# A change to a kernel

A Trainium2 kernel in raw Bass. Each change is traced through the code before it is run; then its result is given, and at the end why.

## The inputs

From the reference program:

~~~python
D_MODEL = 1024
BATCH = 1
SEQ = 2048
DEPTH = 2
BLOCK = 128
MLA_HEADS = 6
MLA_Q_RANK = 192
MLA_KV_RANK = 128
MLA_NOPE = 64
MLA_ROPE = 32
MLA_V = 64
DIFF_HEADS = 4
DIFF_QK = 32
DIFF_V = 64
SWA_HEADS = 6
SWA_KV_HEADS = 2
SWA_DIM = 64
WINDOW = 128
W_MLA = MLA_HEADS * MLA_V
W_DIFF = DIFF_HEADS * DIFF_V
W_SWA = SWA_HEADS * SWA_DIM
D_MIX = W_MLA + W_DIFF + W_SWA
IN_SIZES = (MLA_Q_RANK, MLA_KV_RANK, MLA_ROPE,
            DIFF_HEADS * 2 * DIFF_QK, DIFF_HEADS * 2 * DIFF_QK, W_DIFF,
            W_SWA, SWA_KV_HEADS * SWA_DIM, SWA_KV_HEADS * SWA_DIM,
            D_MIX)
D_IN = sum(IN_SIZES)
REL_BUCKETS = 32
REL_MAX_DIST = 128
BIAS_HEADS = DIFF_HEADS + SWA_HEADS
ROPE_THETA = 10000.0
DEEPNORM_ALPHA = (2 * DEPTH) ** 0.25
DEEPNORM_BETA = (8 * DEPTH) ** -0.25
kernel_name = "hymba_style_mla_diff_swa_encoder"
_drawn_inputs = setup_inputs
def setup_inputs(seed: int = 0) -> dict:
    key = jax.random.key(seed)
    ks = jax.random.split(key, 14)
    f32 = jnp.float32
    nrm = lambda k, shape, sc: jax.random.normal(k, shape, f32) * sc
    return {
        "x": nrm(ks[0], (BATCH, SEQ, D_MODEL), 1.0),
        "w_in": nrm(ks[1], (DEPTH, D_MODEL, D_IN), D_MODEL ** -0.5),
        "mla_q_norm": 1.0 + nrm(ks[2], (DEPTH, MLA_Q_RANK), 0.02),
        "mla_kv_norm": 1.0 + nrm(ks[3], (DEPTH, MLA_KV_RANK), 0.02),
        "mla_w_uq": nrm(ks[4], (DEPTH, MLA_Q_RANK, MLA_HEADS * (MLA_NOPE + MLA_ROPE)), MLA_Q_RANK ** -0.5),
        "mla_w_ukv": nrm(ks[5], (DEPTH, MLA_KV_RANK, MLA_HEADS * (MLA_NOPE + MLA_V)), MLA_KV_RANK ** -0.5),
        "diff_lambda": nrm(ks[6], (DEPTH, 4, DIFF_QK), 0.1),
        "diff_subln": 1.0 + nrm(ks[7], (DEPTH, DIFF_V), 0.02),
        "swa_sink": nrm(ks[8], (DEPTH, SWA_HEADS), 0.5),
        "rel_bias": nrm(ks[9], (REL_BUCKETS, BIAS_HEADS), 0.3),
        "w_out": nrm(ks[10], (DEPTH, D_MIX, D_MODEL), DEEPNORM_BETA * D_MIX ** -0.5),
        "ln_g": 1.0 + nrm(ks[11], (DEPTH, D_MODEL), 0.02),
        "ln_b": nrm(ks[12], (DEPTH, D_MODEL), 0.02),
    }
def setup_inputs(seed=0):
    import zlib
    import numpy as np
    out = dict(_drawn_inputs(seed))
    spreads = {}
    factors = {'mla_q_norm': 8.0,
     'mla_kv_norm': 8.0,
     'mla_w_uq': 3.834,
     'mla_w_ukv': 3.647,
     'diff_lambda': 8.0,
     'diff_subln': 8.0,
     'swa_sink': 64.0,
     'rel_bias': 4.791}
    for name, (base, spread) in spreads.items():
        noise = np.random.default_rng([zlib.crc32(name.encode()), seed]).standard_normal(out[name].shape)
        drawn = base * np.exp(spread * noise) if base else spread * noise
        out[name] = __import__('jax').numpy.asarray(drawn.astype(out[name].dtype))
    for name, factor in factors.items():
        out[name] = (out[name] * factor).astype(out[name].dtype)
    return out
~~~

## The kernel

This version passes the check below. Parts that the changes do not touch are left out, as marked.

~~~python
import math
from contextlib import ExitStack
import numpy as np
import concourse.bass as bass
from concourse import mybir
ALU = mybir.AluOpType
ACT = mybir.ActivationFunctionType
F32 = mybir.dt.float32
F32R = mybir.dt.float32r
AX = mybir.AxisListType
ds = bass.ds
DEPTH = 2
SEQ = 2048
D = 1024
P = 128
KD = D // P
NB = SEQ // P
CH = 512
NCH = SEQ // CH
MLA_HEADS, Q_RANK, KV_RANK, NOPE, ROPE, DV = 6, 192, 128, 64, 32, 64
DIFF_HEADS, DIFF_QK = 4, 32
SWA_HEADS, SWA_KV, SWA_DIM, WINDOW = 6, 2, 64, 128
GRP = SWA_HEADS // SWA_KV
D_MIX = (MLA_HEADS + DIFF_HEADS + SWA_HEADS) * DV
REL_BUCKETS, REL_MAX_DIST = 32, 128
# ... lines 26 to 32 left out
N_RAW, N_SPLIT = 8, 8
N_TILES = N_RAW + N_SPLIT
V_HEADS = MLA_HEADS + DIFF_HEADS + SWA_KV
REL_W = 4 * P - 1
# ... lines 37 to 41 left out
O_ROWS, SUMS = 4, 4
def lam_init(layer):
    return 0.8 - 0.6 * math.exp(-0.3 * layer)
def build(nc, x, w_in, w_lat, w_val, q_norm, kv_norm, w_uq, w_uk, w_uv, lam_vecs, subln, sink, rel_bias,
          w_out, ln_g, ln_b, c_ident, c_rope, c_rope_tok, c_onehot, c_window, c_sides, c_blocks, c_rows,
          c_scales, c_pairs, out):
    dram = lambda name, shape: nc.dram_tensor(name, shape, F32).ap()
    rel_d = dram("rel_d", (BIAS_HEADS, REL_W))
    skew_d = dram("skew_d", (BIAS_HEADS, P * REL_W))
    band_d = dram("band_d", (DIFF_HEADS, 2, P, 3 * P))
    band_f_d = dram("band_f_d", (SWA_HEADS, P, 3 * P))
    side_d = dram("side_d", (DIFF_HEADS, 32, SEQ))
    block_d = dram("block_d", (32, SEQ))
    raw_d = dram("raw_d", (N_RAW, P, SEQ))
    split_d = dram("split_d", (2, N_SPLIT * P, SEQ))
# ... lines 57 to 59 left out
    v_d = dram("v_d", (V_HEADS, P, NB, DV))
    o_d = dram("o_d", (D_MIX, SEQ))
    x1_d = dram("x1_d", (SEQ, D))
    with ExitStack() as top:
        ident = top.enter_context(nc.sbuf_tensor("ident", [P, P], F32))
        ident_r = top.enter_context(nc.sbuf_tensor("ident_r", [P, P], F32R))
        ones = top.enter_context(nc.sbuf_tensor("ones", [P, P], F32))
        psum = top.enter_context(nc.psum_tensor("psum", [P, 8, 512], F32))
        totals = top.enter_context(nc.sbuf_tensor("totals", [P, 2, NB, DIFF_HEADS], F32))
        shared = (nc, top, ident, ident_r, ones, psum)
        y_late = nc.alloc_semaphore("y_late")
        tiles = carried_tiles(nc, top)
        over, handed = top.enter_context(ExitStack()), None
        for layer in range(DEPTH):
            src = x if layer == 0 else x1_d
            dst = out if layer == DEPTH - 1 else x1_d
            tables = (rel_bias, c_onehot, c_window, c_sides, c_blocks, c_rows, c_scales,
                      rel_d, skew_d, band_f_d) if layer == 0 else None
            with ExitStack() as ahead:
                carry = tiles, carried_semaphores(nc, layer, ahead)
                input_projection(shared, layer, carry, handed, y_late, c_ident, src, w_in, w_lat, w_val, q_norm, kv_norm, w_uq, w_uk,
                                 w_uv, c_rope, c_rope_tok, raw_d, split_d, mq_d, mk_d, kr_d, v_d)
# ... lines 82 to 90 stand in the diff
def stage(shared, name):
    nc = shared[0]
    ctx = ExitStack()
    used = []
    def sem(n):
        used.append(nc.alloc_semaphore(f"{name}_{n}"))
        return used[-1]
# ... lines 98 to 101 left out
    sb = lambda n, shape, dt=F32: ctx.enter_context(nc.sbuf_tensor(f"{name}_{n}", shape, dt))
    two = lambda n: [sem(f"{n}{b}") for b in range(2)]
    return ctx, sb, sem, two
def carried_tiles(nc, top):
    sb = lambda n, shape, dt=F32: top.enter_context(nc.sbuf_tensor(f"carry_{n}", shape, dt))
    GROUP = 3 * P
    weights = sb("weights", [P, 4 * KD * GROUP], F32R)
    firsts = sb("firsts", [P, 4 * SEQ], F32R)
# ... lines 110 to 116 left out
    return {
# ... lines 118 to 121 left out
        "band_odd": weights[:, 4 * SEQ:4 * SEQ + 6 * P].rearrange("p (a n) -> p a n", a=2),
        "x_lo": firsts[:, :].rearrange("p (k n) -> p k n", n=SEQ // 2),
        "q_op": maps(firsts, 0), "k_op": maps(firsts, 1),
        "x_rows": rows[:, 0:NB * DV], "v_op": rows[:, 0:NB * DV].rearrange("p (b d) -> p b d", d=DV),
# ... lines 126 to 128 left out
        "keys": part(firsts, 0, 2 * SEQ).rearrange("p (h n) -> p h n", n=SEQ),
        "keys_lo": part(firsts, 1, 2 * SEQ).rearrange("p (h n) -> p h n", n=SEQ),
        "w_hi": weights[:, 0:KD * D].rearrange("p (k n) -> p k n", n=D),
        "z_hi": weights[:, KD * D:KD * D + 4 * KD * P].rearrange("p (b k n) -> p b k n", b=2, n=2 * P),
        "w_lo": firsts[:, :].rearrange("p (k n) -> p k n", n=D),
        "uq_hi": ups[:, :].rearrange("p (b n) -> p b n", b=2),
        "band": ups[:, 0:6 * P].rearrange("p (a n) -> p a n", a=2),
        "m_rows": ups[0:SEQ // 2 // P, 6 * P:8 * P].rearrange("p (b n) -> p b n", b=2),
        "vecs": sb("vecs", [P, 4, DIFF_QK]),
        "sinks": sb("sinks", [P, SWA_HEADS]),
        "first_band": rows[:, NB * DV:NB * DV + 4 * 2 * P].rearrange("p (h n) -> p h n", h=4),
        "row_max": sb("row_max", [P, 2, SEQ // 2 // P, NCH]),
        "neg_max": sb("neg_max", [P, 2, SEQ // 2 // P]),
    }
# ... lines 143 to 148 stand in the diff
        nc.clear_and_free_semaphores(list(sems.values()))
        nc.all_engine_barrier()
    ahead.callback(clear)
    return sems
def load_latent_leads(sp, h, q_a, k_a, loaded, mq_d, mk_d, kr_d):
    inc = lambda dst, src: sp.dma_start(dst.bitcast(F32), src).then_inc(loaded, 16)
# ... lines 155 to 170 left out
def input_projection(shared, layer, carry, handed, y_late, c_ident, x, w_in, w_lat, w_val, q_norm, kv_norm, w_uq, w_uk, w_uv, c_rope, c_rope_tok,
                     raw_d, split_d, mq_d, mk_d, kr_d, v_d):
    nc, top, ident, ident_r, ones, psum = shared
    ctx, sb, sem, two = stage(shared, f"in{layer}")
# ... lines 175 to 181 left out
    WSLOTS, SLOTS = 2, 3
# ... lines 183 to 223 left out
    carry, carry_sems = carry
    x_lo, x_rows, wl_hi, wl_lo, wv_hi, wv_lo, rot_a, rot_b, uq_hi = (
        carry[n] for n in ("x_lo", "x_rows", "wl_hi", "wl_lo", "wv_hi", "wv_lo", "rot_a", "rot_b", "uq_hi"))
    q_a, k_a, q_b, k_b, q_rest, k_rest, row_max, neg_max, m_rows = (
        carry[n] for n in ("q_a", "k_a", "q_b", "k_b", "q_rest", "k_rest", "row_max", "neg_max", "m_rows"))
    a_loaded, s_loaded, m_loaded, rest_loaded, ones_in_place, swept, maxed, negated, m_turned, m_copied = (
        carry_sems[n] for n in ("a_loaded", "s_loaded", "m_loaded", "rest_loaded", "ones_set", "swept", "maxed",
                                "negated", "m_turned", "m_copied"))
    with ctx:
# ... lines 233 to 257 left out
        GROUPS = [(wl_hi, wl_lo, w_lat, 0, 0), (wl_hi, wl_lo, w_lat, 1, 1), (wv_hi, wv_lo, w_val, 0, 2),
# ... lines 259 to 311 left out
        with nc.Block() as block:
            @block.sync
            def _(sp):
# ... lines 315 to 363 left out
                def store_tile(g):
# ... lines 365 to 373 left out
                    sp.dma_start(split_d[0, rows, at], out[:, s, :]).then_inc(out_stored[s], 16)
                    sp.wait_ge(tile_lo, split_count(g))
                    s = slot_of["low", g]
                    sp.dma_start(split_d[1, rows, at], out[:, s, :]).then_inc(out_stored[s], 16)
# ... lines 378 to 619 left out
            def _(act):
# ... lines 621 to 675 left out
                for hf in range(2):
# ... lines 677 to 711 left out
                    for t in range(N_TILES):
# ... lines 713 to 717 left out
                        if hf == 1 and t == SWEPT_AT:
# ... lines 719 to 721 left out
                            for a in range(2):
                                row = a * NOPE + ROPE
# ... lines 724 to 861 left out
def load_diff_head(sp, h, q_op, k_op, v_op, band, loaded, v_loaded, split_d, v_d, band_d, side_d, block_d):
    inc = lambda dst, src: sp.dma_start(dst.bitcast(F32), src).then_inc(loaded, 16)
    for m in range(2):
        row = h * (2 * DIFF_QK) + m * DIFF_QK
# ... lines 866 to 875 left out
def latent_attention(shared, layer, tables, carry, lam_vecs, split_d, band_d, side_d, block_d,
                     mq_d, mk_d, kr_d, v_d, o_d):
    nc, top, ident, ident_r, ones, psum = shared
    ctx, sb, sem, two = stage(shared, f"mla{layer}")
    K, H = NOPE + ROPE, MLA_HEADS
    HALF = SEQ // 2
    UNITS, STEPS = 2 * H, 2 * H * NB
    QB = HALF // P
    LEAD, LAG, RING = 4, 2, 6
    S0, A0, PV, AUX = 0, 4, 6, 7
# ... lines 886 to 888 left out
    carry, carry_sems = carry
    o_out, q_rest, k_rest, row_max, neg_max, m_rows = (
        carry[n] for n in ("o_out", "q_rest", "k_rest", "row_max", "neg_max", "m_rows"))
    o_stored = [carry_sems[f"o_stored{b}"] for b in range(2)]
    swept, maxed, negated, m_turned, m_copied = (
        carry_sems[n] for n in ("swept", "maxed", "negated", "m_turned", "m_copied"))
    with ctx:
        q_a, k_a, q_b, k_b = ([carry[n], sb(n, [P, SEQ], F32R)] for n in ("q_a", "k_a", "q_b", "k_b"))
        v_op = sb("v_op", [P, 2, NB, DV])
# ... lines 898 to 902 left out
        scored, exped, pool_added, pv_done, pv_copied, z_psum, o_ready = (
# ... lines 904 to 934 left out
        with nc.Block() as block:
            @block.sync
            def _(sp):
# ... lines 938 to 961 left out
                if tables:
# ... lines 963 to 969 left out
                    for h in range(BIAS_HEADS):
                        row = skew_d[h, P - 1:P - 1 + P * (REL_W - 1)].rearrange("(p n) -> p n", p=P)
                        sp.dma_start(tiles[:, h, :], row[:, 0:3 * P]).then_inc(toeplitz, 16)
                for u in range(UNITS):
# ... lines 974 to 977 left out
                    if tables and u == 4:
# ... lines 979 to 984 left out
                        sp.wait_ge(tiles_lo_ready, DIFF_HEADS)
                        sp.dma_start(band_d[:, 1].rearrange("h p n -> p h n"), tiles[:, 0:DIFF_HEADS, :]
                                     ).then_inc(t_stored, 16)
                    if u == LAST - 3:
                        if tables:
                            sp.wait_ge(t_stored, 16 * 3)
                            for b in range(2):
                                sp.wait_ge(side_stored[b], 16 * (DIFF_HEADS + 1))
                        load_diff_head(sp, 0, carry["q_op"], carry["k_op"], carry["v_op"], carry["band"],
                                       carry_sems["loaded"], carry_sems["v_loaded"], split_d, v_d, band_d, side_d, block_d)
                        sp.dma_start(carry["vecs"][:, :, :], lam_vecs[layer:layer + 1].rearrange("o a n -> o (a n)")
                                     .partition_broadcast(P)).then_inc(carry_sems["lam_loaded"], 16)
            @block.tensor
            def _(pe):
# ... lines 999 to 1008 left out
                def turn_max(u):
                    pe.wait_ge(negated, u + 1)
                    if u >= 2:
                        pe.wait_ge(o_ready, PIECES * (u - 1))
# ... lines 1013 to 1029 left out
                def rest(s):
                    u, kb = s // NB, s % NB
                    h, c = u // 2, u % 2
                    if kb == 0:
                        pe.wait_ge(m_loaded[u % 2], 32 * (u // 2 + 1))
                        if s == 0:
                            pe.wait_ge(carry_sems["ones_set"], 2)
                            pe.wait_ge(carry_sems["rest_loaded"], 32)
# ... lines 1038 to 1042 left out
                def product(s):
# ... lines 1044 to 1054 left out
                    last.then_inc(pv_done, 1)
                def total(u):
# ... lines 1057 to 1059 left out
                    if u >= 1:
                        pe.wait_ge(o_ready, PIECES * u)
# ... lines 1062 to 1090 left out
            def _(act):
                def shift(u):
                    act.wait_ge(m_turned, u + 1)
                    nc.scalar.activation(m_rows[:, u % 2, :], psum[0:QB, AUX, 0:P], ACT.Copy).then_inc(m_copied, 1)
                    act.wait_ge(m_copied, u + 1)
                    h, c = u // 2, u % 2
                    for a in range(2):
                        row = a * NOPE + ROPE
# ... lines 1099 to 1101 left out
                def raw_out(u):
                    act.wait_ge(pv_done, NB * (u + 1))
                    if u >= 2:
                        act.wait_ge(o_ready, PIECES * (u - 1))
                    nc.scalar.activation(o_raw[:, u % 2, :], psum[:, PV, :], ACT.Copy).then_inc(pv_copied, 1)
                for s in range(STEPS + LAG + 1):
# ... lines 1108 to 1110 left out
                    if s < STEPS:
                        act.wait_ge(scored, s + 1)
                        if s >= RING:
                            old = s - RING
                            act.wait_ge(pv_done, old + 1)
# ... lines 1116 to 1127 left out
                    if tables and NB <= s < NB + 4 * DIFF_HEADS + 4 and s % 2 == 0:
# ... lines 1129 to 1134 left out
                        nc.scalar.activation(side[:, n % 2, :].rearrange("p (b n) -> p b n", n=P),
                                             src[:, n % 2 * QB:(n % 2 + 1) * QB].unsqueeze(2).broadcast_to([32, QB, P]),
                                             ACT.Copy).then_inc(side_ready, 1)
# ... lines 1138 to 1140 left out
            def _(pool):
                done = 0
                for u in range(UNITS):
# ... lines 1144 to 1147 left out
                    for n, kb in enumerate(range(1, NB)):
# ... lines 1149 to 1153 left out
                        nc.gpsimd.tensor_tensor(acc, start, probs[:, s % RING, mine], ALU.add).then_inc(pool_added, 1)
# ... lines 1155 to 1166 left out
            def _(dve):
# ... lines 1168 to 1178 left out
                def divide(u, piece):
                    at = slice(piece * CH // PIECES, (piece + 1) * CH // PIECES)
                    if piece == 0:
                        dve.wait_ge(z_psum, u + 1)
                        dve.wait_ge(pv_copied, u + 1)
                        if u >= 2:
                            dve.wait_ge(o_stored[u % 2], 32 * (u // 2))
                    nc.vector.reciprocal(psum[:, AUX, at], psum[:, AUX, at]).then_inc(inverted, 1)
                    dve.wait_ge(inverted, PIECES * u + piece + 1)
                    nc.vector.tensor_tensor(o_out[:, u % 2, at], o_raw[:, u % 2, at], psum[:, AUX, at], ALU.mult
                                            ).then_inc(o_ready, 1)
                def divide_last():
                    dve.wait_ge(z_psum, UNITS)
                    dve.wait_ge(pv_copied, UNITS)
                    dve.wait_ge(o_stored[LAST % 2], 32 * (LAST // 2))
                    nc.vector.reciprocal(psum[:, AUX, :], psum[:, AUX, :]).then_inc(inverted, 1)
                    dve.wait_ge(inverted, PIECES * LAST + 1)
                    nc.vector.tensor_tensor(o_out[:, LAST % 2, :], o_raw[:, LAST % 2, :], psum[:, AUX, :], ALU.mult
                                            ).then_inc(o_ready, PIECES)
                def add_last(kb):
# ... lines 1199 to 1207 left out
                    nc.vector.tensor_tensor(acc, start, probs[:, s % RING, CH:HALF], ALU.add).then_inc(dve_added, 1)
                for s in range(STEPS + DRAIN + 2):
# ... lines 1210 to 1223 left out
                    if tables and s == T_AT + 1:
                        dve.wait_ge(t_loaded, 16 * 9)
                        for h in range(DIFF_HEADS):
# ... lines 1227 to 1229 left out
                            nc.vector.scalar_tensor_tensor(far_acc[:, h, :], sides[:, 1, :], far[0:32, 1, h:h + 1],
                                                           far_acc[:, h, :], ALU.mult, ALU.add).then_inc(chain, 1)
                        dve.wait_ge(chain, 2 * DIFF_HEADS)
                        nc.vector.tensor_copy(far_hi[:, :, :], far_acc[:, :, :]).then_inc(chain, 1)
                        dve.wait_ge(chain, 2 * DIFF_HEADS + 1)
                        nc.vector.tensor_scalar(far_acc[:, :, :], far_acc[:, :, :], rows[:, 0:1], None, ALU.mult
                                                ).then_inc(chain, 1)
                        dve.wait_ge(chain, 2 * DIFF_HEADS + 2)
                        nc.vector.scalar_tensor_tensor(side_b[:, :, :], far_hi[:, :, :], rows[:, 1:2], far_acc[:, :, :],
                                                       ALU.mult, ALU.add).then_inc(by_block, 1)
                    if tables and s == 2 * NB:
                        dve.wait_ge(toeplitz, 16 * BIAS_HEADS)
                        for h in range(DIFF_HEADS):
                            for n, side_of in enumerate((slice(0, P), slice(2 * P, 3 * P))):
                                nc.vector.tensor_scalar(tiles[:, h, side_of], tiles[:, h, side_of], far[:, n, h:h + 1],
                                                        None, ALU.subtract).then_inc(centred, 1)
                        dve.wait_ge(centred, 2 * DIFF_HEADS)
# ... lines 1247 to 1253 stand in the diff
    UNITS, GROUPS = H * NB, H * NB // 2
    HALF = SEQ // 2
    SLOTS, TURN, PV = 3, 6, 7
    FILL = 2 * (SLOTS + 1)
    DEEP, DEEP1 = 4, 3
# ... lines 1259 to 1276 stand in the diff
        row_max = sb("row_max", [P, 2, 2])
        part_shift = sb("part_shift", [P, 2, 2])
        shift = sb("shift", [P, 2, 2])
        part = sb("part", [P, DEEP1])
        late = sb("late", [P, UNITS - LATE])
        row_sum = sb("row_sum", [P, 2, 2, 2])
        inv1 = sb("inv1", [P, 2])
# ... lines 1284 to 1295 stand in the diff
        def turn_bank(n, c):
            return 0 if n >= LATE and c % 2 else TURN
        def slot_of(i):
            return i % (SLOTS + 1) if i < FILL else (i - FILL) % SLOTS
        def banks(n, m, half):
            slot = slot_of(4 * n + 2 * m + half)
            return psum[:, 2 * slot:2 * slot + 2, :]
        with nc.Block() as block:
            @block.sync
            def _(sp):
                def load(h):
                    b = h % 2
                    load_diff_head(sp, h, q_op[b], k_op[b], v_op[b], band[b], loaded[b], v_loaded[b], split_d, v_d,
                                   band_d, side_d, block_d)
# ... lines 1310 to 1316 stand in the diff
                    if h + 2 < H:
                        load(h + 2)
                    if h == H - 2:
                        for b in range(2):
                            sp.wait_ge(carry_sems[f"o_stored{b}"], 16 * 2 * MLA_HEADS)
                        sp.dma_start(carry["first_band"][:, :, :], band_f_d[0:4, :, P:3 * P].rearrange("h p n -> p h n")
                                     ).then_inc(carry_sems["first_band"], 16)
                        sp.dma_start(carry["sinks"][:, :], sink[layer:layer + 1, :].partition_broadcast(P)
                                     ).then_inc(carry_sems["first_sinks"], 16)
                        for part in range(2):
                            rows = slice((T_SK - T_DQ) * P, (T_SK - T_DQ) * P + SWA_KV * SWA_DIM)
                            src = split_d[part, rows, :].rearrange("(g d) n -> d g n", d=SWA_DIM)
                            if part == 0:
                                for r in range(2):
                                    sp.dma_start(carry["keys"][r * SWA_DIM:(r + 1) * SWA_DIM].bitcast(F32), src
                                                 ).then_inc(carry_sems["keys_loaded"], 16)
                            else:
                                sp.dma_start(carry["keys_lo"][0:SWA_DIM].bitcast(F32), src
                                             ).then_inc(carry_sems["keys_loaded"], 16)
                            rows = slice((T_SQ - T_DQ) * P, (T_SQ - T_DQ) * P + SWA_HEADS * SWA_DIM)
                            sp.dma_start(carry["queries"][part * SWA_DIM:(part + 1) * SWA_DIM, NCH - 1].bitcast(F32),
                                         split_d[part, rows, 0:CH].rearrange("(h d) n -> d h n", d=SWA_DIM)
                                         ).then_inc(carry_sems["q_loaded"], 16)
                for b in range(2):
                    sp.wait_ge(carry_sems[f"o_stored{b}"], 16 * 2 * MLA_HEADS)
# ... lines 1342 to 1346 left out
            def _(pe):
# ... lines 1348 to 1370 left out
                def turns(n, c):
                    if not 0 <= n < UNITS:
                        return
                    if n < LATE:
                        pe.wait_ge(mixed, 2 * n + c // 2 + 1)
                    elif c < 2:
                        pe.wait_ge(dve_mixed, n - LATE + 1)
                    else:
                        pe.wait_ge(mixed, 2 * LATE + n - LATE + 1)
                    if n < LATE or (n, c) == (LATE, 0):
                        if n or c:
                            pe.wait_ge(*copies(n - (c == 0), (c - 1) % 4))
                        else:
                            pe.wait_ge(exped, FILL)
                    elif (n, c) == (LATE, 1):
                        pe.wait_ge(exped, 4 * UNITS)
                    else:
                        pe.wait_ge(*copies(n - (c < 2), (c - 2) % 4))
                    for k in range(4):
                        kb = 4 * c + k
                        last = nc.tensor.transpose(psum[:, turn_bank(n, c), k * P:(k + 1) * P],
                                                   probs[:, n % DEEP, kb * P:(kb + 1) * P], ident[:, :])
                    last.then_inc(turn_done, 1)
                def products(n, place):
                    g = (n - 4) // 2
                    if not 0 <= g < GROUPS:
                        return
                    b, chunk = g // (NB // 2) % 2, 2 * ((n - 4) % 2) + place
                    if chunk == 0 and g >= 1:
                        pe.wait_ge(o_ready, g)
                    pe.wait_ge(*copies(2 * g + 1, chunk))
                    for kb in range(4 * chunk, 4 * chunk + 4):
                        e = kb % 2
                        last = nc.tensor.matmul(psum[e * DV:(e + 1) * DV, PV, 0:2 * P], v_op[b][:, kb, :],
                                                turned[:, g % 2, kb, :], start=(kb < 2), stop=(kb >= NB - 2))
                    if chunk == 3:
                        last.then_inc(pv_done, 1)
                for n in range(UNITS + DRAIN + 2):
# ... lines 1409 to 1426 stand in the diff
            @block.scalar
            def _(act):
                def exp(n, m, half):
                    if m == 0:
                        act.wait_ge(shifted, 2 * n + 1)
                        bias = shift[:, n % 2, 0:1]
                        if n >= DEEP:
                            act.wait_ge(turn_done, 4 * (n - DEEP + 1))
                    else:
                        if half == 0:
# ... lines 1437 to 1441 left out
                        if n >= DEEP1:
                            act.wait_ge(mixed, 2 * (n - DEEP1 + 1))
# ... lines 1444 to 1446 left out
                    nc.scalar.activation(dst[:, half * HALF:(half + 1) * HALF].rearrange("p (a n) -> p a n", n=CH),
                                         banks(n, m, half), ACT.Exp, bias=bias,
                                         accum_out=row_sum[:, n % 2, m, half:half + 1]).then_inc(exped, 1)
                def parts(n):
                    act.wait_ge(shifted, 2 * n + 2)
                    nc.scalar.activation(part[:, n % DEEP1:n % DEEP1 + 1], part_shift[:, n % 2, 0:1], ACT.Exp,
                                         bias=shift[:, n % 2, 1:2], scale=-1.0).then_inc(parted, 1)
                def scale(n):
                    act.wait_ge(ratio_ready, n + 1)
                    first = probs1[:, n % DEEP1, HALF:HALF + CH]
                    nc.scalar.activation(first, first, ACT.Copy, scale=ratio[:, n % 2:n % 2 + 1]).then_inc(act_scaled, 1)
                def copy(n, c):
                    if not 0 <= n < UNITS:
                        return
                    act.wait_ge(turn_done, 4 * n + c + 1)
                    if n >= 4:
# ... lines 1463 to 1497 stand in the diff
                    for k, half in enumerate((0, 1) if n < LATE else (1,)):
                        at = slice(half * HALF, (half + 1) * HALF)
                        second = probs1[:, n % DEEP1, at]
                        factor = part[:, n % DEEP1:n % DEEP1 + 1] if half == 0 else 1.0
                        mine = second if half == 0 else probs1[:, n % DEEP1, HALF + CH:SEQ]
# ... lines 1503 to 1508 stand in the diff
                                                ).then_inc(mixed, 1)
                pool.wait_ge(o_ready, (H - 1) * (NB // 2))
                pool.wait_ge(mixed, LATE + UNITS)
                nc.gpsimd.memset(carry["keys_lo"][SWA_DIM:P].bitcast(F32), 0.0).then_inc(carry_sems["zeroed"], 1)
            @block.vector
            def _(dve):
                def maximum(n, m, half):
                    dve.wait_ge(scored, 4 * n + 2 * m + half + 1)
                    if m == 0:
                        nc.vector.tensor_reduce(row_max[:, n % 2, half:half + 1], banks(n, m, half), AX.XY, ALU.max
# ... lines 1519 to 1522 left out
                    nc.vector.tensor_reduce(part_shift[:, n % 2, half:half + 1], banks(n, m, half), AX.XY, ALU.max,
                                            negate=True).then_inc(maxed, 1)
                def to_shift(n, m):
                    dve.wait_ge(maxed, 4 * n + 2 * m + 2)
                    if n >= 2 and m == 0:
                        dve.wait_ge(exped, 4 * (n - 2) + 2)
                    elif n >= 2:
                        dve.wait_ge(parted, n - 1)
                    if m == 0:
                        nc.vector.tensor_scalar(shift[:, n % 2, 0:1], row_max[:, n % 2, 0:1], row_max[:, n % 2, 1:2], -1.0,
                                                ALU.max, ALU.mult).then_inc(shifted, 1)
                    else:
                        nc.vector.tensor_scalar(shift[:, n % 2, 1:2], part_shift[:, n % 2, 0:1],
                                                part_shift[:, n % 2, 1:2], None, ALU.min).then_inc(shifted, 1)
                def ratios(n):
# ... lines 1538 to 1541 left out
                    nc.vector.tensor_scalar(totals[:, 0, qb, h:h + 1], row_sum[:, n % 2, 0, 0:1], row_sum[:, n % 2, 0, 1:2],
                                            None, ALU.add).then_inc(summed, 1)
# ... lines 1544 to 1549 left out
                    nc.vector.reciprocal(inv1[:, n % 2:n % 2 + 1], totals[:, 1, qb, h:h + 1]).then_inc(inverted, 1)
                    dve.wait_ge(inverted, n + 1)
                    if n >= 2:
                        dve.wait_ge(times_ratio, 2 * (n - 1))
# ... lines 1554 to 1557 left out
                def copy(n, c):
                    if not 0 <= n < UNITS:
                        return
                    dve.wait_ge(turn_done, 4 * n + c + 1)
                    if n >= 4:
                        dve.wait_ge(pv_done, n // 2 - 1)
                    dst, src = copy_args(n, c)
                    nc.vector.tensor_copy(dst, src).then_inc(dve_copied, 1)
                def mix(n):
                    if not LATE <= n < UNITS:
# ... lines 1568 to 1571 left out
                                            ).then_inc(late_ready, 1)
                    dve.wait_ge(late_ready, n - LATE + 1)
                    nc.vector.scalar_tensor_tensor(probs[:, n % DEEP, 0:HALF], probs1[:, n % DEEP1, 0:HALF],
                                                   factor, probs[:, n % DEEP, 0:HALF],
                                                   ALU.mult, ALU.add).then_inc(dve_mixed, 1)
                def output(g):
# ... lines 1578 to 1588 stand in the diff
                                            ).then_inc(lam_chain, 1)
                dve.wait_ge(lam_chain, 2)
                nc.vector.tensor_reduce(dots[:, 0:2], prod[:, :, :], AX.X, ALU.add).then_inc(dots_ready, 1)
                dve.wait_ge(dots_exp, 1)
                nc.vector.tensor_tensor(dots[:, 1:2], dots[:, 3:4], dots[:, 2:3], ALU.subtract).then_inc(lam_chain, 1)
                dve.wait_ge(lam_chain, 3)
                nc.vector.tensor_scalar(dots[:, 0:1], dots[:, 1:2], -lam_init(layer), None, ALU.add
                                        ).then_inc(lam_chain, 1)
# ... lines 1597 to 1602 stand in the diff
                        to_shift(n, 0)
                    if n == UNITS:
                        mix(n - 2)
                    ratios(n - 1)
                    if n == UNITS:
                        mix(n - 1)
                    copy(n - LAG - 1, 3)
                    if on:
                        maximum(n, 1, 0)
                    if n % 2:
# ... lines 1613 to 1619 stand in the diff
    NT = DIFF_HEADS * DV // P
    sb = lambda n, shape, dt=F32: ahead.enter_context(nc.sbuf_tensor(f"early{layer}_{n}", shape, dt))
    early = {n: carry[0][n] for n in ("queries", "keys", "keys_lo", "w_hi", "w_lo", "z_hi", "o_in", "first_band",
                                       "sinks", "x_rows", "wl_hi")}
    first, last = sb("w_raw_first", [P, 4, D]), sb("w_raw_last", [P, D])
    early |= {
        "first": first, "handed": handed,
        "w_raw": [first[:, k, :] for k in range(4)] + [handed[:, k, :] for k in range(3)] + [last[:, :]],
# ... lines 1628 to 1633 left out
    names = ["w_loaded", "g_loaded", "o_loaded", "consts"] + [f"o_stored{b}" for b in range(O_ROWS)]
    sems = {n: nc.alloc_semaphore(f"early{layer}_{n}") for n in names}
# ... lines 1636 to 1639 left out
    return early, carry[1] | sems
def window_attention(shared, layer, early, split_d, v_d, band_f_d, raw_d, w_out, subln, c_pairs, o_d):
    nc, top, ident, ident_r, ones, psum = shared
    ctx, sb, sem, two = stage(shared, f"win{layer}")
    SQ0 = (T_SQ - T_DQ) * P
    O0 = (MLA_HEADS + DIFF_HEADS) * DV
    RING, TURN0, PV = 5, 5, 7
    H = SWA_HEADS
    DEEP, ROWS = 3, O_ROWS
    CO = 2 * P
    early, shared_sems = early
    queries, k_op, k_lo, o_rows = (early[n] for n in ("queries", "keys", "keys_lo", "o_rows"))
    w_raw, w_hi, w_lo, gate, o_in, z_hi = (early[n] for n in ("w_raw", "w_hi", "w_lo", "gate", "o_in", "z_hi"))
    w_loaded, g_loaded, o_loaded, early_consts = (
        shared_sems[n] for n in ("w_loaded", "g_loaded", "o_loaded", "consts"))
    o_stored = [shared_sems[f"o_stored{b}"] for b in range(ROWS)]
    with ctx:
        v_op = sb("v_op", [P, SWA_KV, NB, DV])
# ... lines 1658 to 1668 left out
        q_loaded = [shared_sems["q_loaded"]] + [sem(f"q_loaded{c}") for c in range(1, NCH)]
# ... lines 1670 to 1672 left out
        denoms, inverted, scaled, turn_done, pv_done, o_ready = (
            sem(n) for n in ("denoms", "inverted", "scaled", "turn_done", "pv_done", "o_ready"))
# ... lines 1675 to 1691 left out
        with nc.Block() as block:
            @block.sync
            def _(sp):
                for h in (4, 5, 0, 1, 2, 3):
                    sp.dma_start(band[:, h, :], band_f_d[h]).then_inc(band_loaded[h], 16)
                for c in range(NCH):
                    at = slice(c * CH, (c + 1) * CH)
                    blocks = slice(c * CH // P, (c + 1) * CH // P)
                    sp.dma_start(v_op[:, :, blocks, :],
                                 v_d[MLA_HEADS + DIFF_HEADS:V_HEADS, :, blocks, :].rearrange("g p b d -> p g b d")
                                 ).then_inc(v_loaded[c], 16)
                    if c:
                        for part in range(2):
# ... lines 1705 to 1710 stand in the diff
                             ).then_inc(g_loaded, 16)
                for d_, s_ in ((early["pairs"][:, :], c_pairs), (early["gain"][:, :], subln[layer])):
                    sp.dma_start(d_, s_).then_inc(early_consts, 16)
                for qb in range(NB):
                    sp.wait_ge(o_ready, qb + 1)
                    at = slice(qb * P, (qb + 1) * P)
                    for g in range(SWA_KV):
                        row = O0 + g * GRP * DV
                        sp.dma_start(o_d[row:row + GRP * DV, at].rearrange("(h d) n -> d h n", d=DV),
                                     o_rows[g * DV:(g + 1) * DV, qb % ROWS]).then_inc(o_stored[qb % ROWS], 16)
# ... lines 1721 to 1731 stand in the diff
                        w = width(qb) * P
                        row = probs[:, qb % DEEP, h, 0:w]
                        nc.gpsimd.tensor_scalar(row, row, inv[:, qb % 2, h:h + 1], 1.0, ALU.mult, ALU.mult
                                                ).then_inc(scaled, 1)
            @block.tensor
            def _(pe):
# ... lines 1738 to 1749 left out
                def turns(qb, i):
                    n, g, k = batches(qb)[i]
                    if k == 0:
                        pe.wait_ge(scaled, H * qb + (g + 1) * GRP)
                    if n >= 2:
                        pe.wait_ge(copied[n % 2], n // 2)
                    for r in range(GRP):
                        last = nc.tensor.transpose(psum[:, TURN0 + n % 2, r * P:(r + 1) * P],
                                                   probs[:, qb % DEEP, g * GRP + r, k * P:(k + 1) * P], ident[:, :])
                    last.then_inc(turn_done, 1)
                def pv(qb):
                    a, z = window(qb)
                    if qb >= 1:
                        pe.wait_ge(o_ready, qb)
# ... lines 1764 to 1771 left out
                    last.then_inc(pv_done, 1)
# ... lines 1773 to 1779 left out
                pe.wait_ge(shared_sems["zeroed"], 1)
                pe.wait_ge(shared_sems["keys_loaded"], 16 * 3)
# ... lines 1782 to 1792 left out
            def _(act):
                def exp(qb, h):
                    u, w = H * qb + h, width(qb) * P
                    act.wait_ge(topped, u + 1)
                    if h == 0 and qb >= DEEP:
                        act.wait_ge(turn_done, first_batch[qb - DEEP + 1])
# ... lines 1799 to 1801 left out
                def sink_term(qb):
                    act.wait_ge(gapped, qb + 1)
                    nc.scalar.activation(sink_exp[:, qb % 2, :], sink_gap[:, qb % 2, :], ACT.Exp).then_inc(sink_exped, 1)
                def copy(qb, i):
                    n, dst, src = copy_args(qb, i)
                    if i == 0 and qb >= 2:
                        act.wait_ge(pv_done, qb - 1)
                    act.wait_ge(turn_done, n + 1)
                    nc.scalar.activation(dst, src, ACT.Copy).then_inc(copied[0], 1)
                def cast(n):
# ... lines 1812 to 1815 left out
                    nc.scalar.activation(w_hi[:, k, :], w_raw[k], ACT.Copy).then_inc(w_cast, 1)
                def high_part(n):
                    a, z = PARTS[n]
                    act.wait_ge(part_gated, n + 1)
                    nc.scalar.activation(z_hi[:, 0, a:z], o_in[:, a:z], ACT.Copy).then_inc(part_hi, 1)
                for n in range(NB + 2):
                    if n == NB:
                        act.wait_ge(o_loaded, 16)
                        act.wait_ge(exped, H * NB)
                        nc.scalar.activation(early["sq"][:, :, :], o_in[:, NORM0:NORM1, :], ACT.Square).then_inc(sq_ready, 1)
# ... lines 1826 to 1839 left out
            def _(dve):
                def tops(qb, h):
# ... lines 1842 to 1849 left out
                    nc.vector.tensor_tensor_reduce(psum[:, u % RING, 0:w], psum[:, u % RING, 0:w],
                                                   bias, -SWA_SCALE, neg_sinks[:, h:h + 1],
                                                   ALU.add, ALU.min, neg_top[:, e, h:h + 1]).then_inc(topped, 1)
# ... lines 1853 to 1865 left out
                def copy(qb, i):
                    n, dst, src = copy_args(qb, i)
                    if i == 1 and qb >= 2:
                        dve.wait_ge(pv_done, qb - 1)
                    dve.wait_ge(turn_done, n + 1)
                    nc.vector.tensor_copy(dst, src).then_inc(copied[1], 1)
                def output(qb):
                    dve.wait_ge(pv_done, qb + 1)
                    if qb >= ROWS:
                        dve.wait_ge(o_stored[qb % ROWS], 16 * SWA_KV * (qb // ROWS))
                    nc.vector.tensor_copy(o_rows[:, qb % ROWS], psum[:, PV, 0:GRP * P].rearrange(
                        "p (h n) -> p h n", n=P)).then_inc(o_ready, 1)
                dve.wait_ge(shared_sems["first_sinks"], 16)
                dve.wait_ge(shared_sems["first_band"], 16)
# ... lines 1880 to 1912 left out
def output_projection(shared, layer, early, y_late, x, w_lat, raw_d, o_d, totals, ln_g, ln_b, dst):
    nc, top, ident, ident_r, ones, psum = shared
    ctx, sb, sem, two = stage(shared, f"out{layer}")
# ... lines 1916 to 1923 left out
    early, shared_sems = early
    w_hi, w_lo, z_hi, pairs, gain = (early[n] for n in ("w_hi", "w_lo", "z_hi", "pairs", "gain"))
    o_stored = [shared_sems[f"o_stored{b}"] for b in range(O_ROWS)]
    with ctx:
# ... lines 1928 to 1960 left out
        with nc.Block() as block:
            @block.sync
            def _(sp):
# ... lines 1964 to 1981 left out
                for b in range(O_ROWS):
                    sp.wait_ge(o_stored[b], 16 * SWA_KV * NB // O_ROWS)
# ... lines 1984 to 2257 left out
def t5_buckets():
    rel = np.arange(-(2 * P - 1), 2 * P)
    half = REL_BUCKETS // 2
# ... lines 2261 to 2338 left out
~~~

## The check

Each version is built for the chip and then run in the instruction-level simulator with its race detector on. The run must end, and the outputs must be finite and agree with the reference within bounds. A version can fail by a data race, a semaphore race, a deadlock, NaN or inf, wrong values, a read of memory that it has not written, or a refusal by the build. The simulator fills memory that was never written with NaN and refuses most reads of bytes that still belong to an earlier tile. The race detector takes semaphore waits and drains, with what follows from them, as order. Queue order serves between TensorE's matmuls and transposes, except in the row-tile case below; on another engine it does not order a compute instruction's write after an earlier compute instruction's read, whatever the distance. It also counts as data races, when nothing orders them, two engines on one PSUM bank and 32-partition quadrant, reads included; two matmuls from different row tiles of one tiling mode into one bank and quadrant; and two Pool instructions in which different Q7 cores both read or both write the same 16 partitions, the cores being counted from each operand's start partition. A wait on an engine's compute instruction covers its earlier compute instructions. Most reads of SBUF or PSUM bytes last written under another tensor's name are refused, padding included.

## Change 1, to the kernel above

~~~diff
--- before.py
+++ after.py
@@ -82,9 +82,9 @@
                 over.close()
                 latent_attention(shared, layer, tables, carry, lam_vecs, split_d, band_d, side_d, block_d,
                                  mq_d, mk_d, kr_d, v_d, o_d)
-                diff_attention(shared, layer, carry, sink, split_d, v_d, band_d, band_f_d, side_d, block_d, o_d, totals)
+                handed = over.enter_context(nc.sbuf_tensor(f"handed{layer}", [P, 3, D], F32))
+                diff_attention(shared, layer, carry, sink, split_d, v_d, band_d, band_f_d, side_d, block_d, o_d, totals, handed)
                 with ExitStack() as late:
-                    handed = over.enter_context(nc.sbuf_tensor(f"handed{layer}", [P, 3, D], F32))
                     early = early_output(shared, layer, carry, late, handed)
                     window_attention(shared, layer, early, split_d, v_d, band_f_d, raw_d, w_out, subln, c_pairs, o_d)
                     output_projection(shared, layer, early, y_late, src, w_lat, raw_d, o_d, totals, ln_g, ln_b, dst)
@@ -143,6 +143,7 @@
 def carried_semaphores(nc, layer, ahead):
     names = ["loaded", "v_loaded", "lam_loaded", "o_stored0", "o_stored1", "a_loaded", "s_loaded", "m_loaded",
              "rest_loaded", "ones_set", "swept", "maxed", "negated", "m_turned", "m_copied", "keys_loaded", "q_loaded", "zeroed", "rows_stored0", "rows_stored1",
+             "odd_stored0", "odd_stored1",
              "first_band", "first_sinks"]
     sems = {n: nc.alloc_semaphore(f"carry{layer}_{n}") for n in names}
     def clear():
@@ -1247,7 +1248,7 @@
                         nc.vector.tensor_copy(tiles_hi[:, :, :], tiles[:, 0:DIFF_HEADS, :]).then_inc(tiles_hi_ready, 1)
                     if u == LAST and kb:
                         add_last(kb)
-def diff_attention(shared, layer, carry, sink, split_d, v_d, band_d, band_f_d, side_d, block_d, o_d, totals):
+def diff_attention(shared, layer, carry, sink, split_d, v_d, band_d, band_f_d, side_d, block_d, o_d, totals, handed):
     nc, top, ident, ident_r, ones, psum = shared
     ctx, sb, sem, two = stage(shared, f"diff{layer}")
     H = DIFF_HEADS
@@ -1259,18 +1260,18 @@
     LAG = 2
     DRAIN = 4
     LATE = UNITS - 2
+    ADD_AT = 10
     LOADS = 16 * 14
     carry, carry_sems = carry
     vecs, lam_loaded = carry["vecs"], carry_sems["lam_loaded"]
     with ctx:
         q_op = [carry["q_op"], carry["q_odd"]]
         k_op = [carry["k_op"], carry["k_odd"]]
-        v_op = [carry["v_op"], sb("v_op", [P, NB, DV])]
+        v_op = [carry["v_op"], handed[:, 2, :].rearrange("p (b d) -> p b d", d=DV)]
+        o_head = [sb("o_head", [P, SEQ]), handed[:, 0:2, :].rearrange("p a n -> p (a n)")]
         probs = sb("probs", [P, DEEP, SEQ])
         probs1 = sb("probs1", [P, DEEP1, SEQ])
         turned = sb("turned", [P, 2, NB, 2 * P])
-        o_head = sb("o_head", [DV, 2, SEQ])
-        odd = sb("odd", [DV, 2, 2 * P])
         band = [carry["band"], carry["band_odd"]]
         prod = sb("prod", [P, 2, DIFF_QK])
         dots = sb("dots", [P, 4])
@@ -1284,12 +1285,13 @@
         ratio = sb("ratio", [P, 2])
         loaded, v_loaded = [carry_sems["loaded"], sem("loaded1")], [carry_sems["v_loaded"], sem("v_loaded1")]
         o_stored = [carry_sems[f"rows_stored{b}"] for b in range(2)]
+        odd_stored = [carry_sems[f"odd_stored{b}"] for b in range(2)]
         lam_chain, dots_ready, dots_exp = (sem(n) for n in ("lam_chain", "dots_ready", "dots_exp"))
         scored, maxed, shifted, exped, summed, inverted, ratio_ready = (
             sem(n) for n in ("scored", "maxed", "shifted", "exped", "summed", "inverted", "ratio_ready"))
         parted, act_scaled, late_ready = (sem(n) for n in ("parted", "act_scaled", "late_ready"))
-        times_ratio, mixed, turn_done, pv_done, odd_out, o_ready = (
-            sem(n) for n in ("times_ratio", "mixed", "turn_done", "pv_done", "odd_out", "o_ready"))
+        times_ratio, mixed, turn_done, pv_done, o_ready = (
+            sem(n) for n in ("times_ratio", "mixed", "turn_done", "pv_done", "o_ready"))
         dve_copied, act_copied, dve_mixed = sem("dve_copied"), sem("act_copied"), sem("dve_mixed")
         def copies(n, c):
             return (act_copied, 3 * n + c + 1) if c < 3 else (dve_copied, n + 1)
@@ -1310,7 +1312,7 @@
                 def store(h):
                     b, row = h % 2, (MLA_HEADS + h) * DV
                     sp.wait_ge(o_ready, (h + 1) * (NB // 2))
-                    sp.dma_start(o_d[row:row + DV, :], o_head[:, b, :]).then_inc(o_stored[b], 16)
+                    sp.dma_start(o_d[row:row + DV, :], o_head[b][0:DV, :]).then_inc(o_stored[b], 16)
                 load(1)
                 for h in range(H):
                     store(h)
@@ -1409,18 +1411,17 @@
                     on = n < UNITS
                     if on:
                         scores(n, 0, 0)
-                    turns(n - LAG - 1, 1)
-                    if on:
                         scores(n, 0, 1)
                     turns(n - LAG - 1, 2)
                     products(n, 0)
+                    products(n, 1)
+                    turns(n - LAG - 1, 3)
                     if on:
                         scores(n, 1, 0)
-                    turns(n - LAG - 1, 3)
-                    products(n, 1)
                     turns(n - LAG, 0)
                     if on:
                         scores(n, 1, 1)
+                    turns(n - LAG, 1)
             def copy_args(n, c):
                 dst = turned[:, n // 2 % 2, 4 * c:4 * c + 4, n % 2 * P:(n % 2 + 1) * P]
                 return dst, psum[:, turn_bank(n, c), :].rearrange("p (k n) -> p k n", n=P)
@@ -1463,35 +1464,28 @@
                         act.wait_ge(pv_done, n // 2 - 1)
                     dst, src = copy_args(n, c)
                     nc.scalar.activation(dst, src, ACT.Copy).then_inc(act_copied, 1)
-                def odd_half(g):
-                    if not 0 <= g < GROUPS:
-                        return
-                    act.wait_ge(pv_done, g + 1)
-                    if g >= 2:
-                        act.wait_ge(o_ready, g - 1)
-                    nc.scalar.activation(odd[:, g % 2, :], psum[DV:P, PV, 0:2 * P], ACT.Copy).then_inc(odd_out, 1)
-                act.wait_ge(dots_ready, 1)
-                nc.scalar.activation(dots[:, 2:4], dots[:, 0:2], ACT.Exp).then_inc(dots_exp, 1)
                 for n in range(UNITS + DRAIN + 2):
                     on = n < UNITS
                     if on:
                         exp(n, 0, 0)
                         exp(n, 0, 1)
-                    if n % 2:
-                        odd_half((n - 5) // 2)
                     copy(n - LAG, 0)
                     if on:
                         exp(n, 1, 0)
                     copy(n - LAG, 1)
                     if on:
                         exp(n, 1, 1)
-                    copy(n - LAG, 2)
                     if on:
                         parts(n)
+                    copy(n - LAG, 2)
                     if 1 <= n <= UNITS:
                         scale(n - 1)
             @block.gpsimd
             def _(pool):
+                def add_odd(h):
+                    b, row = h % 2, (MLA_HEADS + h) * DV
+                    pool.wait_ge(o_stored[b], 16 * (h // 2 + 1))
+                    pool.dma_start(o_d[row:row + DV, :], o_head[b][DV:P, :], accum_op=ALU.add).then_inc(odd_stored[b], 16)
                 for n in range(UNITS):
                     pool.wait_ge(ratio_ready, n + 1)
                     done = 2 * n if n < LATE else LATE + n
@@ -1503,6 +1497,8 @@
                         nc.gpsimd.tensor_scalar(mine, mine, ratio[:, n % 2:n % 2 + 1], factor, ALU.mult, ALU.mult
                                                 ).then_inc(times_ratio, 1)
                         pool.wait_ge(times_ratio, done + k + 1)
+                        if half == 1 and n % NB == ADD_AT and n >= NB:
+                            add_odd(n // NB - 1)
                         if half == 1:
                             pool.wait_ge(act_scaled, n + 1)
                         nc.gpsimd.tensor_tensor(probs[:, n % DEEP, at], probs[:, n % DEEP, at], second, ALU.add
@@ -1578,11 +1574,10 @@
                     if not 0 <= g < GROUPS:
                         return
                     h, at = g // (NB // 2), g % (NB // 2) * 2 * P
-                    dve.wait_ge(odd_out, g + 1)
+                    dve.wait_ge(pv_done, g + 1)
                     if at == 0 and h >= 2:
-                        dve.wait_ge(o_stored[h % 2], 16 * (h // 2))
-                    nc.vector.tensor_tensor(o_head[:, h % 2, at:at + 2 * P], psum[0:DV, PV, 0:2 * P],
-                                            odd[:, g % 2, :], ALU.add).then_inc(o_ready, 1)
+                        dve.wait_ge(odd_stored[h % 2], 16 * (h // 2))
+                    nc.vector.tensor_copy(o_head[h % 2][:, at:at + 2 * P], psum[:, PV, 0:2 * P]).then_inc(o_ready, 1)
                 dve.wait_ge(lam_loaded, 16)
                 for a in range(2):
                     nc.vector.tensor_tensor(prod[:, a, :], vecs[:, 2 * a, :], vecs[:, 2 * a + 1, :], ALU.mult
@@ -1597,6 +1592,8 @@
                 dve.wait_ge(lam_chain, 4)
                 for n in range(UNITS + DRAIN + 2):
                     on = n < UNITS
+                    if 1 <= n <= UNITS:
+                        to_shift(n - 1, 1)
                     if on:
                         maximum(n, 0, 0)
                         maximum(n, 0, 1)
@@ -1613,7 +1610,6 @@
                         output((n - 5) // 2)
                     if on:
                         maximum(n, 1, 1)
-                        to_shift(n, 1)
 def early_output(shared, layer, carry, ahead, handed):
     nc = shared[0]
     CO = 2 * P
@@ -1705,6 +1701,8 @@
                             src = split_d[part, SQ0:SQ0 + H * SWA_DIM, at].rearrange("(h d) n -> d h n", d=SWA_DIM)
                             sp.dma_start(queries[part * SWA_DIM:(part + 1) * SWA_DIM, c - 1].bitcast(F32), src
                                          ).then_inc(q_loaded[c], 16)
+                for b in range(2):
+                    sp.wait_ge(shared_sems[f"odd_stored{b}"], 16 * DIFF_HEADS // 2)
                 for k in range(KD):
                     sp.dma_start(w_raw[k], w_out[layer, k * P:(k + 1) * P, :]).then_inc(w_loaded, 16)
                 sp.dma_start(gate[:, :, :], raw_d[T_GATE:N_RAW, :, 0:CO].rearrange("k p n -> p k n")
@@ -1721,11 +1719,14 @@
                     if qb == 3:
                         for b in range(2):
                             sp.wait_ge(o_stored[b], 16 * SWA_KV)
-                        for b in range(2):
-                            sp.wait_ge(shared_sems[f"rows_stored{b}"], 16 * DIFF_HEADS // 2)
                         sp.dma_start(o_in[:, :, :], o_d[:, 0:CO].rearrange("(k p) n -> p k n", p=P)).then_inc(o_loaded, 16)
             @block.gpsimd
             def _(pool):
+                h = DIFF_HEADS - 1
+                row = (MLA_HEADS + h) * DV
+                pool.wait_ge(shared_sems[f"rows_stored{h % 2}"], 16 * (h // 2 + 1))
+                pool.dma_start(o_d[row:row + DV, :], early["handed"][DV:P, 0:2, :].rearrange("p a n -> p (a n)"), accum_op=ALU.add
+                               ).then_inc(shared_sems[f"odd_stored{h % 2}"], 16)
                 for qb in range(NB):
                     pool.wait_ge(inverted, qb + 1)
                     for h in range(H):
~~~

### Trace

1. Hunks in order.
 - Driver: `handed` (12 KiB per partition) is entered before `diff_attention` and passed to it.
 - `carried_semaphores`: adds `odd_stored0` and `odd_stored1`.
 - `diff_attention` signature: gains `handed`.
 - Buffers: `v_op[1]` becomes `handed[:, 2, :]`. `o_head` becomes an 8 KiB tensor plus `handed[:, 0:2, :]`. `odd` goes and `ADD_AT = 10` comes.
 - Semaphores: `odd_stored` is taken from the carried set and `odd_out` goes.
 - `store`: writes `o_head[b][0:DV, :]`.
 - PE loop: `turns` and `products` are reordered.
 - ACT: `odd_half` goes, two `dots` lines go, and `copy(n - LAG, 2)` moves after `parts(n)`.
 - Pool: `add_odd`, an accumulating DMA into `o_d`, called at n = 26, 42, 58.
 - DVE `output`: one copy of bank 7 over 128 partitions, guarded by `pv_done` and `odd_stored`.
 - DVE loop: `to_shift(n, 1)` moves to the start of the next trip.
 - Window SP: waits `odd_stored` before the `w_raw` loads and drops the `rows_stored` wait. Window Pool adds head 3.

2. Placement and space. Diff formerly held `v_op` 4096 B, `o_head` 16384 B and `odd` 2048 B, 22528 B in all. It now holds `handed` 12288 B and `o_head` 8192 B, 20480 B. The total shrinks, so no space question arises. `v_op[1]` is 1024 floats viewed as 16 x 64, and `o_head[1]` is 2 x 1024 viewed as 2048; both shapes fit.

3. Can the head 2 add still be reading `o_head[0]` after the diff stage frees it? `add_odd(2)` is issued at n = 58, and no printed diff line waits for `odd_stored0` to reach 32. `o_head` is the first stage tensor after `handed`. If the stack gives the same base back, `w_raw_first` takes that place next. Its loads follow `sp.wait_ge(shared_sems[f"odd_stored{b}"], 16 * DIFF_HEADS // 2)`, that is 32. Loads into `handed[:, 0:2]` follow the same wait, which covers the head 3 add. The question closes under that layout.

4. DRAM order. Head h's even half is stored with `o_stored[b]` += 16. Pool waits for 16, 16, 32 for heads 0, 1, 2, and the window's Pool waits for 32 for head 3. The Trainium skill's DMA page says that an accumulate reads its destination and writes it later, so the earlier DMA's semaphore must be awaited, and that accumulation belongs to the GpSimd queue. Both hold. `o_in` is loaded at `qb == 3`, after SP has passed both `odd_stored` waits at 32, each of which implies the stores.

5. Reuse of `o_head`. Head 2's first `output` is g = 16, at n = 37, and waits `odd_stored[0]` >= 16. The increment comes from `add_odd(0)` at Pool n = 26. That add waited for store 0, so the even-half read is covered too. Head 3: g = 24, n = 53, `odd_stored[1]` >= 16, from Pool n = 42. The second increments on each semaphore depend on `o_ready` counts that come after these waits, so the counts are not ambiguous.

6. Does `add_odd(0)` close a cycle? Store 0 needs `o_ready` 8, so g = 7, done at DVE n = 19. PE finishes chunk 3 of g = 7 at n = 19, behind `turns(16, 2)`, and needs units up to 16 mixed. Pool at n = 26 has mixed those already. No cycle here.

7. PE order. At even n, `products(n, 1)` takes chunk 1 of unit n-3, whose turn is now issued at the end of trip n-1. At odd n it takes chunk 3 of unit n-4, whose `turns(n-4, 3)` was issued in trip n-1. For n = 4: g = 0, chunk 1, copies(1, 1), with turns(1, 1) issued at the end of n = 3. For n = 5: chunk 3, copies(1, 3), with turns(1, 3) issued at n = 4. The last group, g = 31, is taken at n = 66 and 67, inside the range of 70. Turn order per unit stays 0, 1, 2, 3, so `turn_done` counts keep their meaning. `(LATE, 1)` comes at the end of n = 64, after all scores.

8. Bank 7. DVE reads all four quadrants after `pv_done` >= g+1. The next group's first product waits `o_ready` >= g+1. `odd_half` no longer reads the bank, and `odd_out` has no remaining waiter in the printed lines: `output` now waits `pv_done` directly.

9. `to_shift(n, 1)` now runs first in trip n+1, before `to_shift(n+1, 0)`, so `shifted` still counts 2n+1 then 2n+2. `parts(n)` waits 2n+2. DVE reaches trip n+1 through `maximum(n, 1, 1)`, which needs scores and, for n >= 2, `parted` >= n-1. The last is `to_shift(63, 1)`, admitted by `1 <= n <= UNITS` at n = 64.

10. The removed ACT block, line by line. Besides `odd_half`, the minus lines include `act.wait_ge(dots_ready, 1)` and `nc.scalar.activation(dots[:, 2:4], dots[:, 0:2], ACT.Exp).then_inc(dots_exp, 1)`. Do they return as plus lines? The hunk's new side has three context lines ending in `act_copied`, then directly `for n in range(UNITS + DRAIN + 2):`. The header's counts agree: 35 old lines and 28 new, with ten lines of `odd_half` and `dots` work and its call, plus the moved copy, accounted for.

11. Correction to the count in step 10: the removed lines are nine in the block, two for the `odd_half` call, and one moved copy, so 12 minus and 5 plus (one copy, four for `add_odd`). 35 - 12 + 5 = 28. The `dots` pair is therefore gone.

12. Who still needs it? DVE's prologue keeps `then_inc(dots_ready, 1)`, then `dve.wait_ge(dots_exp, 1)`, then the subtraction of `dots[:, 3:4]` and `dots[:, 2:3]`. The semaphore is freshly made in `lam_chain, dots_ready, dots_exp = (sem(n) ...)`. Could another increment exist? The lines left out in the ACT part lie inside `exp`. The passing version had the removed pair as the one-time producer ahead of the loop, and no printed line elsewhere increments `dots_exp`. It stays 0.

13. Consequence. DVE stops in its prologue before `maximum(0, 0, 0)`. No `shifted` is raised, so ACT stops at `act.wait_ge(shifted, 1)` in `exp(0, 0, 0)`. Pool stops at `ratio_ready` >= 1. PE fills its free score slots and stops on `exped`. SP stops in `store(0)` on `o_ready` >= 8. Nothing can move again.

14. Ranking. The missing `dots_exp` increment is met in layer 0's diff stage on every schedule, before any of the new accumulate DMAs. The other new accesses closed above. The forecast is a hang, with DVE waiting for `dots_exp` to reach 1.

Verdict before the run: it deadlocks (chance of passing: 3 in 100).

### Result

The version deadlocked.

~~~text
DeadlockException: Deadlock detected!
simulate(): machine quiescent with 57 timeline(s) still parked — deadlock:
  core 0 I-10245: parked on SemWait { wait: SyncWait { sync_type: semaphore, id: 144, ant_name: Some("diff0_o_ready"), wait_mode: sem_ge_imm, wait_value: Some(8), wait_reg: None }, receive_overhead_ns: 0 }
  core 0 I-10312: parked on SemWait { wait: SyncWait { sync_type: semaphore, id: 133, ant_name: Some("diff0_exped"), wait_mode: sem_ge_imm, wait_value: Some(1), wait_reg: None }, receive_overhead_ns: 29 }
~~~

## Trying a fix

Steps 10 to 13 found this fault. The printed waits fit them: `diff0_o_ready` at 8 is SP's `store(0)`, and `diff0_exped` at 1 is likely PE asking for a score slot. The missing `dots_exp` producer must return on ACT, before its loop; the rest of the message is cut.

~~~diff
--- before.py
+++ after.py
@@ -1465,4 +1465,6 @@
                     dst, src = copy_args(n, c)
                     nc.scalar.activation(dst, src, ACT.Copy).then_inc(act_copied, 1)
+                act.wait_ge(dots_ready, 1)
+                nc.scalar.activation(dots[:, 2:4], dots[:, 0:2], ACT.Exp).then_inc(dots_exp, 1)
                 for n in range(UNITS + DRAIN + 2):
                     on = n < UNITS
~~~

ACT again waits for `dots_ready` and raises `dots_exp` to 1, so DVE leaves its prologue with `dots[:, 2:4]` written. No space, semaphore or later count changes. The main risk is what the hang hid: the reordered turns and products, the moved `to_shift`, and the accumulating DMAs with their reuse of `handed`. The printed waits order these, but left-out lines in `exp`, `maximum` and `ratios` keep some doubt. Chance of passing: 83 in 100.

The patched version passed the check.

The run confirms that the returned pair ends the deadlock and that nothing the hang had hidden fails in this check; the patched version was not run on a chip. The patch cures the fault: `dots[:, 2:4]` has its producer again. It gives up no overlap and no part of the change's aim. The pair has to come before the ACT loop, since DVE needs it before its own. The identification of PE's wait is marked as likely.

## Why change 1 failed

The deciding rule comes from the code: a wait needs an increment that can reach its value. Before the change, the one-time `ACT.Exp` ahead of the ACT loop raised `dots_exp` and wrote `dots[:, 2:4]` before DVE subtracted them. The Trainium skill's page on debugging hangs lists unsatisfiable semaphore waits as a cause, so a chip would hang too (not run).

The trace in hindsight. The forecast of the trace was right, and by the real cause. Steps 10 to 12 decided it, and step 13's chain agrees with the run.

Step 10 is false in "ten lines of `odd_half` and `dots` work and its call": these are seven, two and two, so eleven. Step 11 already corrects this, and 35 - 12 + 5 = 28 holds.

Step 3 rested on an assumed stack layout. The patched version's pass, with the accumulating DMAs, `handed` placement and reordered turns all kept, leaves no reported fault in them in the simulator. The trace named no second fault, and the run showed none.

To carry over. When a change removes a helper from one engine's block, list every `then_inc` among the deleted lines, including one-time lines beside the helper, and look for a surviving wait on each semaphore in every engine's prologue as well as its loop. Where a wait survives, check that the increments that remain can still reach its value.
